# A change to a kernel

A Trainium2 kernel in Tile. Each change is traced through the code before it is run; then its result is given, and at the end why.

## The inputs

From the reference program:

~~~python
D_MODEL = 1024
BATCH = 1
SEQ = 1024
DEPTH = 2
BLOCK_Q = 128
EPS = 1e-6
NEG_INF = -1e30
ROPE_THETA = 10000.0
MLA_HEADS = 8
MLA_Q_RANK = 256
MLA_KV_RANK = 128
MLA_NOPE = 64
MLA_ROPE = 32
MLA_QK = MLA_NOPE + MLA_ROPE
MLA_V = 64
SB_HEADS = 8
SB_DIM = 64
SB_WIDTH = SB_HEADS * SB_DIM
FOX_HEADS = 16
FOX_DIM = 64
FOX_WIDTH = FOX_HEADS * FOX_DIM
D_FF = ((8 * D_MODEL // 3 + 255) // 256) * 256
EVEN_IN = MLA_Q_RANK + MLA_KV_RANK + MLA_ROPE + 3 * SB_WIDTH
EVEN_OUT = MLA_HEADS * MLA_V + SB_WIDTH
ODD_IN = 3 * FOX_WIDTH + FOX_HEADS
ODD_OUT = FOX_WIDTH
kernel_name = 'hybrid_mla_stickbreaking_fox_block'
_drawn_inputs = setup_inputs
def setup_inputs(seed: int = 0) -> dict:
    key = jax.random.key(seed)
    ks = iter(jax.random.split(key, 32))
    def dense(shape):
        return jax.random.normal(next(ks), shape, jnp.float32) * shape[0] ** -0.5
    def gain(n):
        return 1.0 + 0.1 * jax.random.normal(next(ks), (n,), jnp.float32)
    x = jax.random.normal(next(ks), (BATCH, SEQ, D_MODEL), jnp.float32)
    offsets = jax.random.randint(next(ks), (BATCH, 1), 0, SEQ, dtype=jnp.int32)
    positions = (offsets + jnp.arange(SEQ, dtype=jnp.int32)[None, :]).astype(jnp.int32)
    return {
        'x': x,
        'positions': positions,
        'l0_attn_norm': gain(D_MODEL),
        'l0_w_in': dense((D_MODEL, EVEN_IN)),
        'l0_mla_q_a_norm': gain(MLA_Q_RANK),
        'l0_mla_w_q_up': dense((MLA_Q_RANK, MLA_HEADS * MLA_QK)),
        'l0_mla_kv_a_norm': gain(MLA_KV_RANK),
        'l0_mla_w_kv_up': dense((MLA_KV_RANK, MLA_HEADS * (MLA_NOPE + MLA_V))),
        'l0_mla_q_norm': gain(MLA_QK),
        'l0_mla_k_norm': gain(MLA_QK),
        'l0_w_o': dense((EVEN_OUT, D_MODEL)),
        'l0_ffn_norm': gain(D_MODEL),
        'l0_w_gate': dense((D_MODEL, D_FF)),
        'l0_w_up': dense((D_MODEL, D_FF)),
        'l0_w_down': dense((D_FF, D_MODEL)),
        'l1_attn_norm': gain(D_MODEL),
        'l1_w_in': dense((D_MODEL, ODD_IN)),
        'l1_fox_f_bias': 3.0 + 0.5 * jax.random.normal(next(ks), (FOX_HEADS,), jnp.float32),
        'l1_fox_q_norm': gain(FOX_DIM),
        'l1_fox_k_norm': gain(FOX_DIM),
        'l1_w_o': dense((ODD_OUT, D_MODEL)),
        'l1_ffn_norm': gain(D_MODEL),
        'l1_w_gate': dense((D_MODEL, D_FF)),
        'l1_w_up': dense((D_MODEL, D_FF)),
        'l1_w_down': dense((D_FF, D_MODEL)),
    }
def setup_inputs(seed=0):
    import zlib
    import numpy as np
    out = dict(_drawn_inputs(seed))
    spreads = {}
    factors = {'l0_mla_q_a_norm': 5.447,
     'l0_mla_kv_a_norm': 3.097,
     'l0_mla_q_norm': 4.685,
     'l0_mla_k_norm': 4.721,
     'l1_attn_norm': 2.751,
     'l1_fox_q_norm': 5.196,
     'l1_fox_k_norm': 5.103}
    for name, (base, spread) in spreads.items():
        noise = np.random.default_rng([zlib.crc32(name.encode()), seed]).standard_normal(out[name].shape)
        drawn = base * np.exp(spread * noise) if base else spread * noise
        out[name] = __import__('jax').numpy.asarray(drawn.astype(out[name].dtype))
    for name, factor in factors.items():
        out[name] = (out[name] * factor).astype(out[name].dtype)
    return out
~~~

## The kernel

This version passes the check below. Parts that the changes do not touch are left out, as marked.

~~~python
import math
from contextlib import ExitStack
import numpy as np
import concourse.bass as bass
import concourse.tile as tile
from concourse import mybir
F32 = mybir.dt.float32
F32R = mybir.dt.float32r
BF16 = mybir.dt.bfloat16
I32 = mybir.dt.int32
AF = mybir.ActivationFunctionType
ALU = mybir.AluOpType
AX = mybir.AxisListType
PSUM = bass.MemoryType.PSUM
DRAM = bass.MemoryType.DRAM
P = 128
T = 1024
H = 512
EPS = 1e-6
NEG = -1e30
NB = T // P
VW = 65
DOWN = (3, 3, 3, 2)
ORDER = (1, 6, 5, 7, 2, 4, 3)
MU = (62, 2, 2)
BUFS = {"b4": 28, "TA": 3, "TB": 3, "C": 6, "hA": 2, "hB": 2, "r1": 1, "U2": 1, "U3": 1, "rs0": 1, "rs1": 1, "raw": 6, "S": 3, "wo": 5,
        "M": 2, "m8": 2, "mr": 2, "rd": 2, "rr": 2}
BANKS = {"pa": 2, "pb": 2, "pc": 2, "pd": 2}
AR = {"Sm": ("pa", "pb", "pc"), "sm": ("pa", "pb", "pc"), "St": ("pa", "pb", "pc")}
LAG = 12
RLAG = 7
MOFF = 56
PRE = 2
AMD = {(6, 0), (7, 0)}
FGT = 7
LATE = (0,)
PESQ = (0, 16)
EB4 = 3
SQT = "C"
VPRE = 6
GA = {0: (0, 2), 8: (0, 2), 16: (0, 1, 2, 3), 24: (0, 2)}
ROT = {"f": 2, "m": 2}
HK0 = (63, 70, 80)
HK1 = (127, 134, 144)
RINGS = {"T": ("TA", "TB"), "mt": ("S", "TB"), "hl": ("hA", "hB"), "hm": ("hA",), "s": ("hB", "b4"), "m": ("hA", "b4", "hB", "b4"), "f": ("hA", "b4", "hB", "b4"),
         "Ex": ("TA", "TB", "b4"), "Ey": ("TA", "TB", "raw"), "Ez": ("TA", "raw", "TB", "S"), "Eb": ("TA", "b4", "TB", "b4"),
         "ba": ("pa",), "bb": ("pb",), "bc": ("pc",), "pm": ("pd",), "mu": ("pc",), "Ss": ("pa", "pb"),
         **AR}
MAGIC = 12582912.0
PI_A, PI_B, PI_C = 6.28125, 1.9350051879882812e-3, 3.0199159819567529e-7
CST = {}
# ... lines 52 to 56 left out
CSTW = _off
CSTP = CST["ceil"][1]
class Steps:
    def __init__(self, gen, n, each):
        self.gen, self.due, self.each = gen, {}, each
        self.steps = range(0, n)
    def run(self, t):
        if t == self.steps[-1]:
            for _ in self.gen:
                pass
        elif t % self.each == 0:
            next(self.gen, None)
class Heads:
    def __init__(self, k, ph, n, lag, first, second, load, vsrc, oS, hooks={}, keep=False):
        self.hooks, self.keep = hooks, keep
        self.k, self.ph, self.n, self.lag, self.first, self.second, self.load = k, ph, n, lag, first, second, load
        self.vsrc, self.oS = vsrc, oS
        self.st, self.fix, self.due, self.ob = {}, {}, {}, {}
        self.steps = range(-3, n * NB + lag + 8 + 2 * RLAG)
    def later(self, k, f, *args):
        self.due.setdefault(self.step + k, []).append((f, args))
    def run(self, t):
        self.step = t
        k, n, st = self.k, self.n, self.st
        h, b = divmod(t + 3, NB)
        if h < n and b == 0:
            st[h] = {"h": h, "s": self}
            self.load(self, st[h], 0)
        if h < n and b == 6:
            self.load(self, st[h], 1)
        g, c = divmod(t - self.lag + VPRE, NB)
        if 0 <= g < n and c == 0 and g % 2 == 0:
            self.v = k.loadv(self.vsrc, g // 2)
        g, c = divmod(t - self.lag, NB)
        if 0 <= g < n and c == 0:
            if g % 2 == 0:
                self.o = [k.tl(x, "o") for x in (("rs0", "rs1") if g // 2 % 2 else ("U2", "U3"))]
            st[g].update(v=self.v, vi=g % 2, o=self.o, oS=self.oS[g // 2])
            st.pop(g - 2, None)
        h, b = divmod(t, NB)
        if 0 <= h < n:
            self.first(st[h], (b + ROT.get(self.ph, 0)) % NB, b)
        if 0 <= g < n:
            self.second(st[g], c)
        for f, args in self.due.pop(t, ()):
            f(*args)
        if t in self.hooks:
            self.hooks[t]()
def drive(*streams):
    at = min(s.steps[0] + o for s, o in streams)
    end = max(s.steps[-1] + o for s, o in streams)
    for t in range(at, end + 1):
        for s, o in streams:
            if t - o in s.steps:
                s.run(t - o)
    assert not any(s.due for s, _ in streams)
class Trunk:
    def __init__(self, tc, I, out):
        self.tc, self.nc, self.I, self.out = tc, tc.nc, I, out
        self.turn = {}
        self.rings = dict(RINGS)
    def tl(self, tag, name, shape=(P, H), dt=F32):
        if tag in self.rings:
            tag = self.ring(tag)
        return self.big.tile(list(shape), dt, name=name, tag=tag, bufs=BUFS[tag])
    def ring(self, name):
        tags = self.rings[name]
        self.turn[name] = n = self.turn.get(name, -1) + 1
        self.last = tags[n % len(tags)]
        return self.last
    def hl(self, name, shape=(P, 2, H), dt=F32R, ring="hl"):
        return self.tl(ring, name, shape, dt)
    def bank(self, name, shape=(P, H), ring="St"):
        return self.ps.tile(list(shape), F32, name=name, tag=self.ring(ring), bufs=BANKS[self.last])
    def split(self, hi, lo, src, sign=1.0):
        nc = self.nc
        if sign == 1.0:
            nc.scalar.activation(hi, src, AF.Copy)
            nc.vector.tensor_tensor(lo, src, hi.bitcast(F32), ALU.subtract)
        else:
            nc.scalar.activation(hi, src, AF.Copy, scale=sign)
            nc.vector.scalar_tensor_tensor(lo, src, sign, hi.bitcast(F32), ALU.mult, ALU.subtract)
    def add(self, o, a, b, pool=False):
        (self.nc.gpsimd if pool else self.nc.vector).tensor_tensor(o, a, b, ALU.add)
    def gadd(self, o, a, b, op):
        return self.nc.gpsimd.tensor_tensor(o, a, b, op)
    def load(self, dst, src):
        return self.nc.sync.dma_start(dst, src)
    def constants(self, es):
        tc, nc, I = self.tc, self.nc, self.I
        cp = self.cp
        c = cp.tile([P, CSTP], F32, name="cst")
        self.load(c, I["cst"][:, 0:CSTP])
        m = self.hl("cstm", (P, CSTW - CSTP), F32)
        self.load(m, I["cst"][:, CSTP:CSTW])
        self.c = lambda n: c[:, CST[n][0]:CST[n][1]]
        def cm(n):
            return m[:, CST[n][0] - CSTP:CST[n][1] - CSTP]
        self.ident = self.c("ident")
        self.identb = cp.tile([P, P], BF16, name="identb")
        nc.vector.tensor_copy(self.identb, self.ident)
        self.ceil = self.c("ceil")
        self.zi = cp.tile([P, H], F32, name="zi")
        nc.vector.memset(self.zi, 0.0)
        nc.vector.tensor_copy(self.zi[:, H - P:H], self.ident)
        self.maskk = cp.tile([P, 2 * P], BF16, name="maskkb")
        nc.vector.tensor_copy(self.maskk, cm("maskk"))
        self.maskq = cp.tile([P, P], BF16, name="maskqb")
        nc.vector.tensor_scalar(self.maskq, self.ceil, 0.0, None, ALU.min)
        self.blk = cp.tile([P, 2, 32], F32R, name="blkr")
        nc.vector.tensor_copy(self.blk, cm("blk").rearrange("p (a b) -> p a b", a=2))
        self.rblk = cp.tile([P, 32], F32R, name="rblkr")
        nc.vector.tensor_copy(self.rblk, cm("rblk"))
        self.kblk = cp.tile([P, 32], F32R, name="kblkr")
        nc.vector.tensor_copy(self.kblk, cm("kblk"))
        self.oner = cp.tile([P, P], F32R, name="oner")
        nc.vector.tensor_scalar(self.oner, self.ident, 0.0, 1.0, ALU.mult, ALU.add)
        self.one = self.oner.bitcast(F32)
        self.eps = cp.tile([P, 1], F32, name="eps")
        nc.vector.memset(self.eps, EPS)
        g = cp.tile([P, I["gains"].shape[1]], F32, name="gains")
        self.load(g, I["gains"])
        self.g = g
        self.gq = cp.tile([P, 3], F32, name="gq")
        nc.vector.tensor_scalar(self.gq[:, 0:2], g[:, 35:37], 96 ** -0.5, None, ALU.mult)
        nc.vector.tensor_scalar(self.gq[:, 2:3], g[:, 39:40], 0.125, None, ALU.mult)
        self.gn = cp.tile([P, 2], F32, name="gn")
        nc.vector.tensor_scalar(self.gn[:, 0:1], self.gq[:, 2:3], -1.0, None, ALU.mult)
        nc.vector.tensor_scalar(self.gn[:, 1:2], g[:, 40:41], -1.0, None, ALU.mult)
        self.half = cp.tile([P, P], F32R, name="halfr")
        nc.vector.tensor_copy(self.half, cm("half"))
        self.dr = es.enter_context(tc.tile_pool(name="dram", bufs=1, space=DRAM))
    def rstd(self, out, ps, n, tag="T"):
        nc = self.nc
        rows = ps.shape[0]
        y = self.tl(tag, "y", ps.shape)
        out = y if out is None else out
        t = self.tl(tag, "t", ps.shape)
        nc.scalar.activation(y, ps, AF.Abs_reciprocal_sqrt, bias=self.eps[0:rows], scale=1.0 / n)
        nc.vector.scalar_tensor_tensor(t, y, -0.5 / n, y, ALU.mult, ALU.mult)
        nc.vector.scalar_tensor_tensor(t, ps, n * EPS, t, ALU.add, ALU.mult)
        nc.vector.scalar_tensor_tensor(out, t, 1.5, y, ALU.add, ALU.mult)
        return out
    def xadds(self, xa, xb):
        X11, X12, X21, X22 = xa[0], xa[1], xb[0], xb[1]
        T1 = self.tl("T", "T1")
        self.gadd(T1, X12, X11, ALU.subtract)
        T2 = self.tl("T", "T2")
        self.gadd(T2, X22, T1, ALU.subtract)
        T3 = X12
        self.gadd(T3, X22, X12, ALU.subtract)
        T4 = self.tl("T", "T4")
        self.gadd(T4, T2, X21, ALU.subtract)
        return (1, X11), (6, T2), (5, T1), (7, T3), (2, X21), (4, T4), (3, X22)
    def xprep(self, X, i, xa, xb):
        self.xsplit(X, i, self.xadds(xa, xb))
    def xsplit(self, X, i, parts):
        for n, s in parts:
            t = self.tl("b4", "xo", (P, 2, H), F32R)
            X[n, i] = t
            self.split(t[:, 0], t[:, 1], s)
    def pair(self, w, nk, X, evac, first=None, acc=None):
        nc = self.nc
        raw = []
        for b in range(4):
            t = self.tl("raw", "raw", (P, 4, P))[:, 0:nk]
            self.load(t, w[:, b])
            raw.append(t)
        A11, A12, A21, A22 = raw
        def s(name):
            return self.tl("S", name, (P, 4, P))[:, 0:nk]
        S1 = s("S1")
        self.gadd(S1, A21, A22, ALU.add)
        S2 = s("S2")
        self.gadd(S2, S1, A11, ALU.subtract)
        S3 = s("S3")
        self.gadd(S3, A11, A21, ALU.subtract)
        S4 = s("S4")
        self.gadd(S4, A12, S2, ALU.subtract)
        A = {}
        src = {1: A11, 6: S2, 5: S1, 7: S3, 2: A12, 4: A22, 3: S4}
        for n in ORDER:
            t = self.tl("hl" if first and n in ORDER[5:] else "wo", "wo", (P, 2, 4, P), F32R)
            self.split(t[:, 0, 0:nk], t[:, 1, 0:nk], src[n], -1.0 if n == 4 else 1.0)
            A[n] = t
        if first or acc is None:
            r1 = self.tl("r1", "r1")
            U2 = self.tl("U2", "U2")
            U3 = self.tl("U3", "U3")
        if first:
            return self.kmajor(A, X, first, evac, r1, U2, U3)
        ba, bb, bc = [self.bank(n, ring=n) for n in ("ba", "bb", "bc")]
        def prod(n, bank, first):
            m = 0
            for k in range(nk):
                for a, b in ((0, 0), (0, 1), (1, 0)):
                    nc.tensor.matmul(bank, A[n][:, a, k], X[n, k][:, b], start=first and m == 0,
                                     stop=m == 3 * nk - 1, skip_group_check=True)
                    m += 1
        if acc is not None:
            r = {}
            def plus(ti, hf, bank):
                if (ti, hf) not in r:
                    r[ti, hf] = acc(ti, hf)
                nc.vector.tensor_tensor(r[ti, hf], bank, r[ti, hf], ALU.add)
            prod(1, ba, True)
# ... lines 263 to 268 left out
            plus(1, 1, bc)
            prod(7, bb, False)
            plus(1, 1, bb)
            evac(1, 1, r[1, 1])
            prod(2, ba, False)
            plus(0, 0, ba)
            evac(0, 0, r[0, 0])
            prod(4, bb, False)
            plus(1, 0, bb)
            evac(1, 0, r[1, 0])
            prod(3, bc, False)
            plus(0, 1, bc)
            evac(0, 1, r[0, 1])
            return
        prod(1, ba, True)
        nc.scalar.copy(r1, ba)
        prod(6, bb, True)
        nc.vector.tensor_tensor(U2, bb, r1, ALU.add)
        prod(5, bc, True)
        prod(7, bb, False)
        nc.vector.tensor_tensor(U3, bb, r1, ALU.add)
        prod(2, ba, False)
        evac(0, 0, ba, None)
        evac(1, 1, bc, U3)
        prod(4, bb, False)
        evac(1, 0, bb, r1)
        prod(3, bc, False)
        evac(0, 1, bc, U2)
    def kmajor(self, A, X, ks, evac, r1, U2, U3):
        nc = self.nc
        bank = {n: self.bank(f"P{n}", ring=r) for n, r in
                ((1, "ba"), (6, "bb"), (5, "bc"), (7, "bb"), (2, "ba"), (4, "pm"), (3, "bc"))}
        for m, k in enumerate(ks):
            for n in ORDER:
                for i, (a, b) in enumerate(((0, 0), (0, 1), (1, 0))):
                    nc.tensor.matmul(bank[n], A[n][:, a, k], X[n, k][:, b], start=m == 0 and i == 0,
                                     stop=m == len(ks) - 1 and i == 2, skip_group_check=True)
        nc.scalar.copy(r1, bank[1])
        nc.vector.tensor_tensor(U2, bank[6], r1, ALU.add)
        nc.vector.tensor_tensor(U3, bank[7], U2, ALU.add)
        evac(0, 0, bank[2], r1)
        evac(1, 1, bank[5], U3)
        nc.vector.tensor_tensor(U2, bank[5], U2, ALU.add)
        evac(1, 0, bank[4], U3)
        evac(0, 1, bank[3], U2)
    def emul(self, out, bank, add, m):
        nc = self.nc
        if add is None:
            nc.vector.tensor_tensor(out, bank, m, ALU.mult)
        else:
            nc.vector.tensor_tensor(out, bank, add, ALU.add)
            self.gadd(out, out, m, ALU.mult)
    def spill_hl(self, dst, hf, c, lo_pool=False, swap=False, ring="hl", gain=None):
        nc = self.nc
        t = self.hl("sp", ring=ring)
        hi, lo = (t[:, 1], t[:, 0]) if swap else (t[:, 0], t[:, 1])
        nc.scalar.activation(hi, c, AF.Copy, scale=1.0 if gain is None else gain)
        if gain is not None:
            nc.vector.scalar_tensor_tensor(lo, c, gain, hi.bitcast(F32), ALU.mult, ALU.subtract)
        elif lo_pool:
            self.gadd(lo, c, hi.bitcast(F32), ALU.subtract)
        else:
            nc.vector.tensor_tensor(lo, c, hi.bitcast(F32), ALU.subtract)
        nc.sync.dma_start(dst.rearrange("l p t -> p l t")[:, :, hf * H:(hf + 1) * H], t.bitcast(F32))
    def entry(self, gcol):
        return {"X": {}, "g": gcol, "rs": [self.tl(f"rs{h}", f"rs{h}", dt=F32R if gcol == 16 else F32) for h in range(2)], "n": 0}
    def absorb(self, e, i, x, out=None):
        if e["g"] not in LATE:
            self.squares(e, x, out)
        nc = self.nc
        q = []
        for a, k in enumerate((i, i + 4)):
            row = []
            pr = self.hl("xg2", dt=F32) if out == "hl" else None
            for h in range(2):
                c = x[a][h]
                y = pr[:, h] if out == "hl" else self.tl("C", "xg")
                gain = self.g[:, e["g"] + k:e["g"] + k + 1]
                if 2 * a + h in GA[e["g"]]:
                    nc.scalar.activation(y, c, AF.Copy, scale=gain)
                else:
                    nc.vector.tensor_scalar(y, c, gain, None, ALU.mult)
                row.append(y)
            q.append(row)
        self.xprep(e["X"], i, q[0], q[1])
        if e["g"] in LATE:
            self.squares(e, x, out)
        if i == 3:
            self.norms(e)
    def squares(self, e, x, out):
        nc = self.nc
        for a in range(2):
            for h in range(2):
                first = e["n"] < 2
                pe = e["g"] in PESQ
                sq = e["rs"][h] if first and not pe else self.tl(SQT if out is True else "T", "sq")
                nc.scalar.activation(sq, x[a][h], AF.Square)
                if pe:
                    if e["n"] == 0:
                        e["pm"] = self.bank("pmr", ring="pm")
                    nc.tensor.matmul(e["pm"][64 * h:64 * h + 64], self.one[:, 0:64], sq, start=first, stop=e["n"] > 13,
                                     skip_group_check=True)
                elif not first:
                    self.add(e["rs"][h], e["rs"][h], sq)
                e["n"] += 1
    def eps_rows(self, e):
        nc = self.nc
        for h in range(2):
            v = self.tl("T", "ev", (64, H))
            nc.vector.tensor_scalar(v, e["pm"][64 * h:64 * h + 64], EPS / 1024, EPS * EPS, ALU.mult, ALU.add)
            t = e["rs"][h]
            nc.scalar.copy(t[0:64], v)
            nc.vector.tensor_tensor(t[64:P], v, t[0:64].bitcast(F32), ALU.subtract)
    def from_eps(self, em):
        nc = self.nc
        out = []
        for h in range(2):
            pm = self.bank("pme", ring="pm")
            nc.tensor.matmul(pm, self.oner, em[h], start=True, stop=True)
            n = 64 * EPS
            y = self.tl("T", "ye")
            t = self.tl("T", "te")
            nc.scalar.activation(y, pm, AF.Abs_reciprocal_sqrt, scale=1.0 / n)
            nc.vector.scalar_tensor_tensor(t, y, -0.5 / n, y, ALU.mult, ALU.mult)
            nc.vector.tensor_tensor(t, pm, t, ALU.mult)
            r = self.tl(f"rs{h}", f"rs{h}")
            nc.vector.scalar_tensor_tensor(r, t, 1.5, y, ALU.add, ALU.mult)
            out.append(r)
        return out
    def norms(self, e):
        if e["g"] == 16:
            return self.eps_rows(e)
        if e["g"] in PESQ:
            r = self.rstd(None, e["pm"], 1024)
            for h in range(2):
                for b in range(2):
                    self.nc.scalar.copy(e["rs"][h][64 * b:64 * b + 64], r[64 * h:64 * h + 64])
            return
        for h in range(2):
            t = self.hl("ahl")
            self.split(t[:, 0], t[:, 1], e["rs"][h])
            pm = self.bank("pmr", ring="pm")
            self.ssq_mm(pm, self.oner, t, True, True)
            self.rstd(e["rs"][h], pm, 1024)
    def enter(self, src, gcol):
        e = self.entry(gcol)
        for i in range(4):
            q = []
            for k in (i, i + 4):
                x = self.tl("b4" if i < EB4 else "hl", "x", (P, 2, H))
                for h in range(2):
                    self.load(x[:, h], src[k * P:(k + 1) * P, h * H:(h + 1) * H])
                q.append([x[:, 0], x[:, 1]])
            self.absorb(e, i, q, True)
        return e["X"], e["rs"]
    def sq_hl(self, c):
        nc = self.nc
        sq = self.tl("T", "sqh")
        nc.scalar.activation(sq, c, AF.Square)
        t = self.hl("sqhl")
        nc.vector.tensor_copy(t[:, 0], sq)
        self.gadd(t[:, 1], sq, t[:, 0].bitcast(F32), ALU.subtract)
        return t
    def ssq_mm(self, ps, lhsT, t, start, stop):
        nc = self.nc
        nc.tensor.matmul(ps, lhsT, t[:, 0], start=start, stop=False, skip_group_check=True)
        nc.tensor.matmul(ps, lhsT, t[:, 1], start=False, stop=stop, skip_group_check=True)
    def ssq_full(self, ps, lhsT, c, start, stop, tag="T"):
        sq = self.tl(tag, "sqf")
        self.nc.scalar.activation(sq, c, AF.Square)
        self.nc.tensor.matmul(ps, lhsT.bitcast(F32), sq, start=start, stop=stop, skip_group_check=True)
    def vtile(self, ring):
        t = self.hl("vhl", (P, 4, 2, 2, VW), ring=ring)
        for l in range(2):
            self.nc.gpsimd.memset(t[:, :, :, l, 64:VW].bitcast(F32), 1.0 - l)
        return t
    def v_rows(self, dst, hf, c):
        nc = self.nc
        pm = self.bank("pmv", (P, 4, 2, 64), ring="pm")
        for b in range(4):
            nc.tensor.transpose(pm[:, b].rearrange("p a d -> p (a d)"), c[:, b * P:(b + 1) * P], self.ident)
        t = self.vtile("hl")
        nc.scalar.activation(t[:, :, :, 0, 0:64], pm, AF.Copy)
        nc.vector.tensor_tensor(t[:, :, :, 1, 0:64], pm, t[:, :, :, 0, 0:64].bitcast(F32), ALU.subtract)
        nc.sync.dma_start(dst[:, hf * 4:hf * 4 + 4], t.bitcast(F32))
    def rope_tables(self):
        nc, I, d = self.nc, self.I, self.dr
        pos = d.tile([16, T], I32, name="posr")
# ... lines 457 to 463 left out
        for name, quarter in (("cos", 1), ("sin", 0)):
            k = self.tl("T", f"k{name}", (P, P))
            nc.vector.tensor_scalar(k, ang, 0.5 / math.pi, 0.25 * quarter, ALU.mult, ALU.add)
            nc.vector.tensor_scalar(k, k, MAGIC, None, ALU.add)
            nc.vector.tensor_scalar(k, k, MAGIC, None, ALU.subtract)
            r = self.tl("T", f"r{name}", (P, 2, P))
            r0 = r[:, 0]
# ... lines 471 to 478 left out
            sc = d.tile([2, 16, T], F32, name=f"{name}d")
# ... lines 480 to 482 left out
    def rope_load(self):
        out = []
        for sc, name in zip(self.tabs, ("cos", "sin")):
            t = self.tl("b4", name, (P, T))
            for i in range(4):
                self.load(t[32 * i:32 * i + 32], sc)
            out.append(t)
        self.cos, self.sin = out
    def rotate(self, out, src, hf):
        nc = self.nc
        sl = slice(hf * H, (hf + 1) * H)
        sw = self.tl("mt", "sw")
        nc.vector.stream_shuffle(sw, src, list(range(16, 32)) + list(range(16)))
        self.gadd(sw, sw, self.sin[:, sl], ALU.mult)
        self.gadd(out, src, self.cos[:, sl], ALU.mult)
        self.gadd(out, out, sw, ALU.add)
    def layer0_in(self):
        nc, I, tc = self.nc, self.I, self.tc
        d = self.dr
        self.mq = d.tile([6, 2, P, T], F32, name="mq")
        self.mk = d.tile([6, 2, P, T], F32, name="mk")
        self.sq = d.tile([4, 2, P, T], F32, name="sq")
        self.sk = d.tile([4, 2, P, T], F32, name="sk")
        self.vS = d.tile([8, P, NB, 2, 2, VW], F32, name="vS")
        X, rs = self.enter(I["xT"], 0)
        w = I["w0in"]
        craw = d.tile([2, P, T], F32, name="craw")
        kraw = d.tile([2, P, T], F32, name="kraw")
        def ev_raw(dst):
            def f(ti, hf, bank, add):
                c = self.tl("C", "c")
                self.emul(c, bank, add, rs[hf])
                nc.sync.dma_start(dst[ti, :, hf * H:(hf + 1) * H], c)
            return f
        def ev_hl(dst, j):
            def f(ti, hf, bank, add):
                c = self.tl("C", "c")
                self.emul(c, bank, add, rs[hf])
                self.spill_hl(dst[j + ti], hf, c)
            return f
        def ev_v(j):
            def f(ti, hf, bank, add):
                c = self.tl("C", "c")
                self.emul(c, bank, add, rs[hf])
                self.v_rows(self.vS[j + ti], hf, c)
            return f
        self.pair(w[0], 4, X, ev_raw(craw), first=(0, 1, 2, 3))
        self.rope_tables()
        self.pair(w[1], 4, X, ev_raw(kraw))
        for j in (0, 2):
            self.pair(w[2 + j // 2], 4, X, ev_hl(self.sq, j))
            if j == 0:
                self.latents(craw, kraw)
        for j in (0, 2):
            self.pair(w[4 + j // 2], 4, X, ev_hl(self.sk, j))
        for j in (0, 2):
            self.pair(w[6 + j // 2], 4, X, ev_v(4 + j))
        self.craw, self.kraw = craw, kraw
    def latents(self, craw, kraw):
        nc = self.nc
        self.nS = self.dr.tile([3, 2, P, 2, H], F32, name="nS")
        for i, n, src, gcol in ((0, 2, craw, 32), (2, 1, kraw, 34)):
            for h in range(2):
                ps = self.bank("psn", ring="pm")
                cs = []
                for k in range(n):
                    c = self.tl("C", "cs")
                    self.load(c, src[k, :, h * H:(h + 1) * H])
                    self.ssq_full(ps, self.one, c, k == 0, k == n - 1)
                    cs.append(c)
                r = self.rstd(None, ps, n * P)
                for k in range(n):
                    nc.vector.scalar_tensor_tensor(cs[k], cs[k], self.g[:, gcol + k:gcol + k + 1], r, ALU.mult, ALU.mult)
# ... lines 556 to 559 left out
        nc, I = self.nc, self.I
# ... lines 561 to 578 left out
        def normed(i, n, h):
            row = []
            for k in range(n):
                t = self.tl("b4", "n", (P, 2, H), F32R)
                self.load(t.bitcast(F32), self.nS[i + k, h])
                row.append(t)
            return row
        def up(wh, rhs):
            ps = self.bank("psu", ring="mu")
            n, m = 3 * len(rhs), 0
            for k, r in enumerate(rhs):
                for a, b in ((0, 0), (0, 1), (1, 0)):
                    nc.tensor.matmul(ps, wh(a, k), r[:, b], start=m == 0, stop=m == n - 1)
                    m += 1
            return ps
        def spread(rr, j):
            pb = self.bank("pb", ring="mu")
            nc.tensor.matmul(pb, sel[:, j], rr, start=True, stop=True)
            return pb
# ... lines 598 to 617 left out
        def place(h, which, g, us, rr):
            dst = self.mq if which == 0 else self.mk
            gq = self.gq if which == 0 else self.g[:, 37:39]
            u = us[0]
            nc.vector.tensor_scalar(u, u, gq[:, 1:2], None, ALU.mult)
            self.rotate(u, u, h)
            for n in (1, 2):
                nc.vector.scalar_tensor_tensor(us[n], us[n], gq[:, 0:1], spread(rr, n), ALU.mult, ALU.mult)
                self.spill_hl(dst[2 * g + n - 1], h, us[n], lo_pool=True, ring="hm")
            nc.vector.tensor_tensor(u, u, spread(rr, 0), ALU.mult)
            self.spill_hl(dst[4 + g], h, u, lo_pool=True, ring="hm")
# ... lines 629 to 666 left out
    def layer1_in(self, e):
        nc, I, tc = self.nc, self.I, self.tc
        d = self.dr
        self.fq = d.tile([8, 2, P, T], F32, name="fq")
        self.fk = d.tile([8, 2, P, T], F32, name="fk")
        self.vF = d.tile([8, P, NB, 2, 2, VW], F32, name="vF")
        X, em = e["X"], e["rs"]
# ... lines 674 to 699 left out
        def ev_v(j):
            def f(ti, hf, bank, add):
                c = self.tl("C", "c")
                self.emul(c, bank, add, rs[hf])
                self.v_rows(self.vF[j + ti], hf, c)
            return f
# ... lines 706 to 716 left out
    def forget(self, X, rs):
        nc, I, d = self.nc, self.I, self.dr
        self.crow = d.tile([2, 16, T], F32, name="crow")
        def ft(name, shape, dt=F32):
            return self.tl("T", name, shape, dt)
        wf = self.tl("T", "wf", (P, 8, 16))
# ... lines 723 to 725 left out
        self.split(wh[:, :, 0:16], wh[:, :, 32:48], wf)
        def mm(ps, n, base, start, stop):
            for k in range(4):
                for b in range(2):
                    nc.tensor.matmul(ps, wh[:, base + k], X[n, k][:, b], start=start and k == 0 and b == 0,
                                     stop=stop and k == 3 and b == 1, skip_group_check=True)
# ... lines 732 to 740 left out
        fz = d.tile([16, T], F32, name="fz")
        flog = d.tile([16, T], F32, name="flog")
# ... lines 743 to 754 left out
        nc.scalar.activation(e, e, AF.Exp, scale=-1.0)
# ... lines 756 to 759 left out
        nc.scalar.activation(u, l, AF.Exp, scale=-1.0)
# ... lines 761 to 764 left out
        last = self.cp.tile([16, 1], F32, name="flast")
        ncr = d.tile([16, T], F32, name="ncr")
# ... lines 767 to 779 left out
        hl = ft("fchl", (P, 2, P), F32R)
        self.split(hl[:, 0], hl[:, 1], g)
        for i in range(2):
            nc.sync.dma_start(self.crow[i].rearrange("h (b t) -> (h b) t", b=NB), hl[:, i].bitcast(F32))
    def operand(self, name, lo, hi):
        t = self.tl("b4", name, (P, T), F32R)
        self.load(t[0:64].bitcast(F32), lo)
        self.load(t[64:P].bitcast(F32), hi)
        return t
    def loadv(self, src, j):
        v = []
        for b in range(0, NB, 3):
            n = min(3, NB - b)
            t = self.tl("b4", "v", (P, 3, 2, 2, VW), F32R)[:, 0:n]
            self.load(t.bitcast(F32), src[j, :, b:b + n])
            v.append(t)
        return v
    def fixed(self, s, name, h, row):
        key = (name, h % 4)
        if key not in s.fix:
            t = self.tl("b4", f"{name}{key[1]}", (P, T), F32R)
            n = P - row
            self.nc.vector.tensor_scalar(t[row:P], self.one[0:n, 0:1].broadcast_to([n, T]), 0.0, None, ALU.mult)
            s.fix[key] = t
            return t, True
        return s.fix[key], False
# ... lines 806 to 825 left out
    def mla_load(self, s, a, part):
# ... lines 827 to 830 left out
        for n, src, m in ((("QH", self.mq, 0), ("KH", self.mk, 0)) if part == 0 else
# ... lines 832 to 835 left out
            self.load(t[0:64].bitcast(F32), src[h // 2, m, r])
            self.load(t[64:96].bitcast(F32), src[4 + h // 4, m, rr])
            o[n] = t
        if part == 0:
# ... lines 840 to 843 left out
    def chunks(self, w):
        for hf in range(1 + (w > H)):
            c0 = hf * H
            c1 = min(c0 + H, w)
            yield hf, c0, c1, min(T, -(-c1 // 256) * 256)
    def scores_max(self, a, i, b):
# ... lines 850 to 853 left out
        M = a["M"]
        lhs, rhs = a["max"]
        for hf, c0, c1, e1 in self.chunks(w):
            S = self.bank("Sm", ring="Sm")
# ... lines 858 to 861 left out
            if diag:
                nc.tensor.matmul(S[:, n - P:n], self.identb, self.maskq, start=False, stop=True, skip_group_check=True)
            m = i + 4 * hf
            nc.vector.tensor_reduce(M[:, m:m + 1], S[:, 0:n], AX.X, ALU.max)
        if b == NB - 1:
# ... lines 867 to 869 left out
            mr = self.tl("mr", "mr", (NB, P), F32R)
            nc.scalar.copy(mr, pt)
            nc.scalar.dma_start(a["mrow"].bitcast(F32), mr.bitcast(F32))
    def softmax_block(self, a, j):
        nc = self.nc
        q0 = j * P
        for hf in range(q0 // H, 2):
# ... lines 877 to 880 left out
            S = self.bank("St", ring="St")
# ... lines 882 to 886 left out
            if diag:
                w = q0 + P - s
                nc.tensor.matmul(S[:, o:o + w], self.identb, self.maskk[:, 2 * P - w:2 * P], start=False, stop=True,
                                 skip_group_check=True)
            E = self.tl("T", "E")
            nc.scalar.activation(E[:, o:H], S[:, o:H], AF.Exp)
            t = self.hl("p", ring=a["s"].ph)
            ph, pl = t[:, 0], t[:, 1]
            nc.scalar.activation(ph[:, o:H], S[:, o:H], AF.Exp)
            nc.vector.tensor_tensor(pl[:, o:H], E[:, o:H], ph[:, o:H].bitcast(F32), ALU.subtract)
            a["s"].later(2, self.pv, a, j, hf, o, ph, pl)
    def pv(self, a, j, hf, o, ph, pl):
        nc = self.nc
        if j == 0 and hf == 0:
            a["O"] = [self.bank(f"O{h}", ring="pm") for h in range(2)]
        v = a["v"][j // 3][:, j % 3, a["vi"]]
        last = j == 4 * hf + 3
        for m, (l, p) in enumerate(((0, ph), (1, ph), (0, pl))):
            nc.tensor.matmul(a["O"][hf][0:VW, o:H], v[:, l], p[:, o:H], start=j == 0 and m == 0,
                             stop=last and m == 2, skip_group_check=True)
        if last:
            self.finish(a, hf)
    def finish(self, a, hf):
# ... lines 910 to 913 left out
        if a["s"].ph == "s":
            nc.scalar.copy(o[r:r + 64], O[0:64])
            if a["vi"] == 1:
                nc.sync.dma_start(a["oS"][:, cols], o)
            return
        if hf == 0:
            a["dn"] = self.tl("b4", "dn", (P, T))
        nc.scalar.copy(a["dn"][64:65, cols], O[64:65])
        nc.vector.tensor_copy(o[r:r + 64], O[0:64])
        if hf == 0:
            return
        if a["vi"] == 0:
            a["s"].rd = self.dr.tile([2, T], F32, name="rd", tag="rd", bufs=2)
# ... lines 927 to 931 left out
    def invert(self, a, rc):
        nc = self.nc
        self.tc.keep_in_program_order(nc.vector.reciprocal(rc, rc))
        rr = self.dr.tile([2, T], F32, name="rr", tag="rr", bufs=2)
        nc.gpsimd.dma_start(rr.rearrange("a (p k) -> p a k", k=NB), rc)
        rb = self.tl("b4", "rb", (P, T))
        for i in range(2):
            nc.gpsimd.dma_start(rb[64 * i:64 * i + 64], rr[i].unsqueeze(0).broadcast_to([64, T]))
        a["s"].later(RLAG, self.scale, a, rb)
    def scale(self, a, rb):
        nc = self.nc
        for hf in range(2):
            o = a["o"][hf]
            self.gadd(o, o, rb[:, hf * H:(hf + 1) * H], ALU.mult)
            if a["s"].keep and a["h"] == a["s"].n - 1:
                continue
            nc.gpsimd.dma_start(a["oS"][:, hf * H:(hf + 1) * H], o)
    def stick_load(self, s, a, part):
        if part:
            return
        h = a["h"]
        r = slice((h % 2) * 64, (h % 2) * 64 + 64)
        q, k = self.sq[h // 2], self.sk[h // 2]
        a.update(QA=self.operand("QA", q[0, r], q[1, r]),
                 KA=self.operand("KA", k[0, r], k[0, r]),
                 KB=self.operand("KB", k[1, r], k[1, r]), A={}, At={})
    def atile(self, a, i):
        n, o = {7: (0, 0), 6: (1, 0), 0: (1, 7), 5: (2, 0), 1: (2, 6), 4: (3, 0), 2: (3, 5), 3: (4, 0)}[i]
        if n not in a["At"]:
            a["At"][n] = self.tl("b4", f"A{n}", (P, T))
        a["A"][i] = a["At"][n][:, o * P:(o + i + 1) * P]
        return a["A"][i]
    def stick_block(self, a, i, b):
# ... lines 965 to 967 left out
        A = self.atile(a, i)
        om = {}
        for hf, c0, c1, e1 in self.chunks(w):
            S = self.bank("Sz", ring="Ss")
            for t, n in ((a["KA"], 0), (a["KB"], 1)):
                nc.tensor.matmul(S[:, 0:e1 - c0], a["QA"][:, i * P:(i + 1) * P], t[:, c0:e1], start=n == 0,
                                 stop=n == 1, skip_group_check=True)
            nc.scalar.activation(A[:, c0:c1], S[:, 0:c1 - c0], AF.Sigmoid, scale=0.125)
            om[hf] = self.tl("TA", "om")
            nc.scalar.activation(om[hf][:, 0:c1 - c0], S[:, 0:c1 - c0], AF.Sigmoid, scale=-0.125)
        up = None
        for hf, c0, c1, e1 in reversed(list(self.chunks(w))):
            R = self.tl("C", "R")
# ... lines 981 to 990 left out
    def stick_out(self, a, j):
        nc = self.nc
        for hf in range(j // 4, 2):
            S = self.bank("Sa", ring="Ss")
            i0 = max(j, 4 * hf)
            o = (i0 - 4 * hf) * P
            for i in range(i0, 4 * hf + 4):
                nc.tensor.transpose(S[:, (i - 4 * hf) * P:(i - 4 * hf + 1) * P], a["A"][i][:, j * P:(j + 1) * P],
                                        self.ident)
            t = self.hl("p", ring=a["s"].ph)
            ph, pl = t[:, 0], t[:, 1]
            self.split(ph[:, o:H], pl[:, o:H], S[:, o:H])
            a["s"].later(1, self.pv, a, j, hf, o, ph, pl)
    def out_x(self, X, oS, i, last=None):
        q = []
        for k in (2 * i, 2 * i + 1):
            if last is not None and k % 2:
                q.append(last)
                continue
            x = self.tl("b4", "o2", (P, T))
            self.load(x, oS[k])
            q.append((x[:, 0:H], x[:, H:T]))
        self.xprep(X, i, q[0], q[1])
    def out_proj(self, w, X, res, dst, e, order):
        nc = self.nc
        for p in range(4):
            got = {}
            def place(ti, hf):
                return slice((p + 4 * ti) * P, (p + 4 * ti + 1) * P), slice(hf * H, (hf + 1) * H)
            def start(ti, hf):
                if ti not in got:
                    got[ti] = self.hl("res", dt=F32)
                r = got[ti][:, hf]
                self.load(r, res[place(ti, hf)])
                return r
            def done(ti, hf, r):
                nc.sync.dma_start(dst[place(ti, hf)], r)
                got[ti, hf] = r
            def f(ti, hf, bank, add):
                r = start(ti, hf)
                if add is not None:
                    self.gadd(r, r, add, ALU.add)
                nc.vector.tensor_tensor(r, bank, r, ALU.add)
                done(ti, hf, r)
            if p == 0:
                self.pair(w[p], 4, X, f, first=order)
            else:
                self.pair(w[p], 4, X, done, acc=start)
            self.absorb(e, p, [[got[t, h] for h in range(2)] for t in range(2)])
    def ffn(self, l, e, src, dst, nxt):
        nc, I = self.nc, self.I
        hS = self.dr.tile([22, P, T], F32, name=f"hS{l}")
        X, rs = e["X"], e["rs"]
        wg, wu = I[f"w{l}g"], I[f"w{l}u"]
        early = []
        def hadds(i):
            q = []
            for k in (2 * i, 2 * i + 1):
                t = self.hl("hld", dt=F32)
                self.load(t.rearrange("p a b -> p (a b)"), hS[k])
                q.append((t[:, 0], t[:, 1]))
            return self.xadds(*q)
        for i in range(11):
            s2 = {}
            def fg(ti, hf, bank, add):
                c = self.tl("C", "s")
                self.emul(c, bank, add, rs[hf])
                nc.scalar.activation(c, c, AF.Silu)
                self.gadd(c, c, rs[hf], ALU.mult)
                s2[ti, hf] = c
            def fu(ti, hf, bank, add):
                s = s2[ti, hf]
                if add is None:
                    nc.vector.tensor_tensor(s, bank, s, ALU.mult)
                else:
                    u = self.tl("T", "u")
                    nc.vector.tensor_tensor(u, bank, add, ALU.add)
                    self.gadd(s, s, u, ALU.mult)
                nc.sync.dma_start(hS[2 * i + ti, :, hf * H:(hf + 1) * H], s)
            self.pair(wg[i], 4, X, fg, first=i == 0 and (0, 1, 2, 3))
            if i == 10:
                for k in range(PRE):
                    early.append(hadds(k))
            self.pair(wu[i], 4, X, fu)
        acc = {}
        base = 0
        for c, nk in enumerate(DOWN):
            X = {}
            for i in range(nk):
                self.xsplit(X, i, early.pop(0) if early else hadds(base + i))
            end = c == len(DOWN) - 1
            for p in range(4):
                got = {}
                def place(ti, hf):
                    return slice((p + 4 * ti) * P, (p + 4 * ti + 1) * P), slice(hf * H, (hf + 1) * H)
                def start(ti, hf):
                    key = (p, ti, hf)
                    if c == 0:
                        if p == 0 or (p == 1 and ti == 0):
                            acc[key] = self.tl("C", "acc")
                        else:
                            if (p, ti, 1 - hf) not in acc:
                                acc[p, ti] = self.tl("b4", "acc2", (P, 2, H))
                            acc[key] = acc[p, ti][:, hf]
                        self.load(acc[key], src[place(ti, hf)])
                    return acc[key]
                def done(ti, hf, r):
                    if end:
                        nc.sync.dma_start(dst[place(ti, hf)], r)
                        got[ti, hf] = r
                def f(ti, hf, bank, add):
                    r = start(ti, hf)
                    if add is not None:
                        self.gadd(r, r, add, ALU.add)
                    nc.vector.tensor_tensor(r, bank, r, ALU.add)
                    done(ti, hf, r)
                if p == 0:
                    self.pair(I[f"w{l}d{c}"][p], nk, X, f, first=tuple(range(nk)))
                else:
                    self.pair(I[f"w{l}d{c}"][p], nk, X, done, acc=start)
                if end and nxt is not None:
                    self.absorb(nxt, p, [[got[t, h] for h in range(2)] for t in range(2)], "hl")
            base += nk
    def run(self):
        tc, nc, I = self.tc, self.nc, self.I
        with ExitStack() as es:
            self.cp = es.enter_context(tc.tile_pool(name="const", bufs=1))
            self.big = es.enter_context(tc.tile_pool(name="big", bufs=1))
            self.ps = es.enter_context(tc.tile_pool(name="psum", bufs=1, space=PSUM))
            self.constants(es)
            d = self.dr
            self.rows = d.tile([4, T], F32, name="rows")
            nc.sync.dma_start(self.rows, I["rows"])
            oS = d.tile([8, P, T], F32, name="oS0")
            x1 = d.tile([T, T], F32, name="x1")
            x2 = d.tile([T, T], F32, name="x2")
            x3 = d.tile([T, T], F32, name="x3")
            oS1 = d.tile([8, P, T], F32, name="oS1")
            self.layer0_in()
            X = {}
            m = Heads(self, "m", 8, LAG, self.scores_max, self.softmax_block, self.mla_load, self.vS, oS, {
                HK0[0]: lambda: self.out_x(X, oS, 2), HK0[1]: lambda: self.out_x(X, oS, 3), HK0[2]: lambda: self.out_x(X, oS, 0)},
                True)
            drive((Steps(self.mla_up(), MU[0], MU[1]), MU[2]),
                  (Heads(self, "s", 8, 8, self.stick_block, self.stick_out, self.stick_load, self.vS[4:8], oS[4:8]), 0),
                  (m, MOFF))
            self.out_x(X, oS, 1, m.o)
            e = self.entry(8)
            self.out_proj(I["w0o"], X, I["xT"], x1, e, (2, 3, 0, 1))
            n = self.entry(16)
            self.ffn(0, e, x1, x2, n)
            self.layer1_in(n)
            X = {}
            m = Heads(self, "f", 16, LAG, self.scores_max, self.softmax_block, self.fox_load, self.vF, oS1, {
                HK1[0]: lambda: self.out_x(X, oS1, 0), HK1[1]: lambda: self.out_x(X, oS1, 1),
                HK1[2]: lambda: self.out_x(X, oS1, 2)}, True)
            drive((m, 0))
            self.out_x(X, oS1, 3, m.o)
            e = self.entry(24)
            self.out_proj(I["w1o"], X, x2, x3, e, (0, 1, 2, 3))
            self.ffn(1, e, x3, self.out, None)
def _pairs(W, tiles, kt1, kt2):
    ks1 = np.concatenate([np.arange(k * P, (k + 1) * P) for k in kt1])
    ks2 = np.concatenate([np.arange(k * P, (k + 1) * P) for k in kt2])
    out = np.empty((len(tiles), P, 4, len(kt1), P), W.dtype)
    for i, (c1, c2) in enumerate(tiles):
        for b, (c, ks) in enumerate(((c1, ks1), (c1, ks2), (c2, ks1), (c2, ks2))):
            out[i, :, b] = W[ks][:, c].reshape(len(kt1), P, P).transpose(1, 0, 2)
    return out
def _cols(start):
    return np.arange(start, start + P)
def _constants():
    c = np.zeros((P, CSTW), np.float32)
    def put(n, a):
        c[:, CST[n][0]:CST[n][1]] = a.reshape(P, -1)
# ... lines 1166 to 1178 left out
def layouts(a):
    W = {k: np.asarray(v) for k, v in a.items()}
    o = {"xT": np.ascontiguousarray(W["x"][0].T), "positions": W["positions"], "cst": _constants(),
         "rows": np.repeat(np.array([[1.0], [1.0], [-1.0], [0.0]], np.float32), T, 1)}
    lo, hi = [0, 1, 2, 3], [4, 5, 6, 7]
    kr = np.tile(np.arange(384, 416), 4)
    tiles = [(_cols(0), _cols(128)), (_cols(256), kr)]
    tiles += [(_cols(416 + 256 * i), _cols(416 + 256 * i + 128)) for i in range(6)]
    o["w0in"] = _pairs(W["l0_w_in"], tiles, lo, hi)
    nope = np.concatenate([np.arange(96 * h, 96 * h + 64) for h in range(8)])
    rope = np.concatenate([np.arange(96 * h + 64, 96 * h + 96) for h in range(8)])
# ... lines 1190 to 1192 left out
    o["wkvup"] = np.ascontiguousarray(W["l0_mla_w_kv_up"][:, np.concatenate([kn, kn + 64])])
    o["w1in"] = _pairs(W["l1_w_in"], [(_cols(256 * i), _cols(256 * i + 128)) for i in range(12)], lo, hi)
    o["w1f"] = np.ascontiguousarray(W["l1_w_in"][:, 3072:3088].reshape(8, P, 16).transpose(1, 0, 2))
    out_tiles = [(_cols(P * p), _cols(P * (p + 4))) for p in range(4)]
    for l in range(2):
        o[f"w{l}o"] = _pairs(W[f"l{l}_w_o"], out_tiles, [0, 2, 4, 6], [1, 3, 5, 7])
        ff = [(_cols(256 * i), _cols(256 * i + 128)) for i in range(11)]
        o[f"w{l}g"] = _pairs(W[f"l{l}_w_gate"], ff, lo, hi)
        o[f"w{l}u"] = _pairs(W[f"l{l}_w_up"], ff, lo, hi)
        b = 0
        for c, nk in enumerate(DOWN):
            o[f"w{l}d{c}"] = _pairs(W[f"l{l}_w_down"], out_tiles, [2 * (b + i) for i in range(nk)],
                                    [2 * (b + i) + 1 for i in range(nk)])
            b += nk
    g = np.zeros((P, 42), np.float32)
    def tall(n):
        return W[n].reshape(-1, P).T
# ... lines 1210 to 1212 left out
    for c, n in ((35, "l0_mla_q_norm"), (37, "l0_mla_k_norm")):
        g[:, c] = np.tile(W[n][:64], 2)
        g[:, c + 1] = np.tile(W[n][64:], 4)
    g[:, 39], g[:, 40] = np.tile(W["l1_fox_q_norm"], 2), np.tile(W["l1_fox_k_norm"], 2)
# ... lines 1217 to 1225 left out
def kernel(**inputs):
    import concourse.bacc as _bacc
    from concourse.bass_utils import run_bass_kernel_spmd as _run
    nc = _bacc.Bacc("TRN2", target_bir_lowering=False, num_devices=1)
    arrays, I = {}, {}
    for name, a in layouts(inputs).items():
        arrays[f"in_{name}_dram"] = a
        I[name] = nc.dram_tensor(f"in_{name}_dram", a.shape, mybir.dt.from_np(a.dtype), kind="ExternalInput").ap()
    out = nc.dram_tensor("out_0_dram", (T, T), F32, kind="ExternalOutput").ap()
# ... lines 1235 to 1239 left out
~~~

## The check

Each version is built for the chip and then run in the instruction-level simulator with its race detector on. The run must end, and the outputs must be finite and agree with the reference within bounds. A version can fail by a data race, a semaphore race, a deadlock, NaN or inf, wrong values, a read of memory that it has not written, or a refusal by the build. The simulator fills memory that was never written with NaN and refuses most reads of bytes that still belong to an earlier tile. Tile gives a tile its slot at its first write; tiles of one tag take their slots in the order in which the code first writes them, while other ready work may be reordered; a deadlock over slots is found when the kernel is built.

## Change 1, to the kernel above

~~~diff
--- before.py
+++ after.py
@@ -128,8 +128,17 @@
         return self.tl(ring, name, shape, dt)
     def bank(self, name, shape=(P, H), ring="St"):
         return self.ps.tile(list(shape), F32, name=name, tag=self.ring(ring), bufs=BANKS[self.last])
-    def split(self, hi, lo, src, sign=1.0):
-        nc = self.nc
+    def split(self, hi, lo, src, sign=1.0, ps=False):
+        nc = self.nc
+        if ps:
+            nc.scalar.activation(hi, src, AF.Copy, scale=sign)
+            b = self.bank("hp", tuple(src.shape), ring="pm")
+            nc.scalar.copy(b, hi.bitcast(F32))
+            if sign == 1.0:
+                nc.vector.tensor_tensor(lo, src, b, ALU.subtract)
+            else:
+                nc.vector.scalar_tensor_tensor(lo, src, sign, b, ALU.mult, ALU.subtract)
+            return
         if sign == 1.0:
             nc.scalar.activation(hi, src, AF.Copy)
             nc.vector.tensor_tensor(lo, src, hi.bitcast(F32), ALU.subtract)
@@ -208,14 +217,14 @@
         T4 = self.tl("T", "T4")
         self.gadd(T4, T2, X21, ALU.subtract)
         return (1, X11), (6, T2), (5, T1), (7, T3), (2, X21), (4, T4), (3, X22)
-    def xprep(self, X, i, xa, xb):
-        self.xsplit(X, i, self.xadds(xa, xb))
-    def xsplit(self, X, i, parts):
+    def xprep(self, X, i, xa, xb, ps=False):
+        self.xsplit(X, i, self.xadds(xa, xb), ps)
+    def xsplit(self, X, i, parts, ps=False):
         for n, s in parts:
             t = self.tl("b4", "xo", (P, 2, H), F32R)
             X[n, i] = t
-            self.split(t[:, 0], t[:, 1], s)
-    def pair(self, w, nk, X, evac, first=None, acc=None):
+            self.split(t[:, 0], t[:, 1], s, ps=ps)
+    def pair(self, w, nk, X, evac, first=None, acc=None, ps=False):
         nc = self.nc
         raw = []
         for b in range(4):
@@ -237,7 +246,7 @@
         src = {1: A11, 6: S2, 5: S1, 7: S3, 2: A12, 4: A22, 3: S4}
         for n in ORDER:
             t = self.tl("hl" if first and n in ORDER[5:] else "wo", "wo", (P, 2, 4, P), F32R)
-            self.split(t[:, 0, 0:nk], t[:, 1, 0:nk], src[n], -1.0 if n == 4 else 1.0)
+            self.split(t[:, 0, 0:nk], t[:, 1, 0:nk], src[n], -1.0 if n == 4 else 1.0, ps)
             A[n] = t
         if first or acc is None:
             r1 = self.tl("r1", "r1")
@@ -332,7 +341,7 @@
         nc.sync.dma_start(dst.rearrange("l p t -> p l t")[:, :, hf * H:(hf + 1) * H], t.bitcast(F32))
     def entry(self, gcol):
         return {"X": {}, "g": gcol, "rs": [self.tl(f"rs{h}", f"rs{h}", dt=F32R if gcol == 16 else F32) for h in range(2)], "n": 0}
-    def absorb(self, e, i, x, out=None):
+    def absorb(self, e, i, x, out=None, ps=False):
         if e["g"] not in LATE:
             self.squares(e, x, out)
         nc = self.nc
@@ -350,7 +359,7 @@
                     nc.vector.tensor_scalar(y, c, gain, None, ALU.mult)
                 row.append(y)
             q.append(row)
-        self.xprep(e["X"], i, q[0], q[1])
+        self.xprep(e["X"], i, q[0], q[1], ps)
         if e["g"] in LATE:
             self.squares(e, x, out)
         if i == 3:
@@ -1035,8 +1044,8 @@
             if p == 0:
                 self.pair(w[p], 4, X, f, first=order)
             else:
-                self.pair(w[p], 4, X, done, acc=start)
-            self.absorb(e, p, [[got[t, h] for h in range(2)] for t in range(2)])
+                self.pair(w[p], 4, X, done, acc=start, ps=True)
+            self.absorb(e, p, [[got[t, h] for h in range(2)] for t in range(2)], ps=True)
     def ffn(self, l, e, src, dst, nxt):
         nc, I = self.nc, self.I
         hS = self.dr.tile([22, P, T], F32, name=f"hS{l}")
@@ -1077,7 +1086,7 @@
         for c, nk in enumerate(DOWN):
             X = {}
             for i in range(nk):
-                self.xsplit(X, i, early.pop(0) if early else hadds(base + i))
+                self.xsplit(X, i, early.pop(0) if early else hadds(base + i), True)
             end = c == len(DOWN) - 1
             for p in range(4):
                 got = {}
@@ -1105,11 +1114,11 @@
                     nc.vector.tensor_tensor(r, bank, r, ALU.add)
                     done(ti, hf, r)
                 if p == 0:
-                    self.pair(I[f"w{l}d{c}"][p], nk, X, f, first=tuple(range(nk)))
+                    self.pair(I[f"w{l}d{c}"][p], nk, X, f, first=tuple(range(nk)), ps=True)
                 else:
-                    self.pair(I[f"w{l}d{c}"][p], nk, X, done, acc=start)
+                    self.pair(I[f"w{l}d{c}"][p], nk, X, done, acc=start, ps=True)
                 if end and nxt is not None:
-                    self.absorb(nxt, p, [[got[t, h] for h in range(2)] for t in range(2)], "hl")
+                    self.absorb(nxt, p, [[got[t, h] for h in range(2)] for t in range(2)], "hl", ps=True)
             base += nk
     def run(self):
         tc, nc, I = self.tc, self.nc, self.I
~~~

### Trace

1. The diff, hunk by hunk.
- `split` gains `ps`: ScalarE writes `hi`, ScalarE copies `hi.bitcast(F32)` into a new PSUM tile "hp" of shape `src.shape` from ring "pm" (tag `pd`, 2 banks), and VectorE forms `lo` from `src` and that tile.
- `xprep`, `xsplit`, `pair` pass `ps` down to `split`.
- `absorb` passes `ps` to `xprep`.
- `out_proj`: `ps=True` on `pair` for p = 1..3 and on every `absorb` (gcol 8 and 24).
- `ffn`: `ps=True` on the `xsplit` of each DOWN chunk, on both `pair` calls, and on `absorb(nxt, ...)` (gcol 16).

2. Are the operands legal? "hp" is F32, shape (128, 512) from `xsplit` or (128, nk, 128) with nk = 4, 3, 2 from `pair`: 2048, 2048, 1536 and 1024 bytes per partition, each within one bank. The Trainium skill, page "PSUM — Partial Sum Buffer", states that ScalarE may write PSUM in 4-byte dtypes and that a VectorE instruction may take at most one tensor input from PSUM. With `ps=True` the `src` in `xsplit` comes from tags "T", "C" or `hl`; the `src` in `pair` comes from "raw" or "S". All are SBUF. The one `split` with a PSUM source, in `stick_out`, keeps `ps=False`. Each new VectorE instruction therefore has exactly one PSUM input.

3. Who writes "hp" before it is read, and are the values kept? `nc.scalar.copy(b, hi.bitcast(F32))` writes the whole tile, since `hi` is `t[:, 0]` or `t[:, 0, 0:nk]`, the same shape as `src`. Its ScalarE neighbour before it is the activation that writes `hi`, a tracked read after write. `scale=sign` with 1.0 is the form `spill_hl` writes out as `scale=1.0`. An fp32 copy returns `hi`, so `lo = sign*src - hi` as before.

4. Do the new writes disturb accumulation? The same page states that ScalarE writes neither set nor clear the written-bits. The printed matmul users of `pd` open with `start=True`: `ssq_mm(pm, self.oner, t, True, True)`, `bank[4]` with `start=m == 0 and i == 0`, "pmr" with `start=first`, "pme", "psn" with `k == 0`, and the O banks of `pv` with `start=j == 0 and m == 0`. No PSUM space is added: `BANKS` stays 2+2+2+2 = 8. What changes is the number of tiles that pass through the two `pd` slots.

5. `out_proj`, layer 0, gcol 8. `PESQ = (0, 16)` excludes 8, so `squares` takes no bank. p = 0: `pair(first=order)` has `ps=False`; `kmajor` holds P4 in `pd` until `evac(1, 0, bank[4], U3)`. `absorb` then cycles seven "hp" tiles, each written by ScalarE and freed by one VectorE read. p = 1..3: seven "hp" in `pair`, with `ba, bb, bc` on `pa`, `pb`, `pc`, then seven in `absorb`. At i = 3, `norms` takes two "pmr" tiles after the last "hp". No tile of `pd` lives across a later first write of `pd` on which its release depends. The closing lines of `finish` are partly left out and are not judged here. Gcol 24 follows the same path.

6. `ffn` DOWN chunks, p = 0 with `ps=True`. Code order: 7·nk "hp" in `xsplit` (21, 21, 21, 14), seven in `pair`, then P4 in `kmajor`. P4 is first written after all of them and needs one slot. Can P4's wait block its own producers? Its producers are the "hp" splits, which come earlier in tag order and release on their own VectorE reads. For p = 1 the seven "hp" follow P4, which is released by an evacuation that does not need them. For c = 0..2 the chain is acyclic.

7. Last chunk of layer 0, c = 3, `absorb(nxt, ...)` with gcol 16. Here 16 is in `PESQ` and not in `LATE`, so `squares` runs first and at `e["n"] == 0` takes `e["pm"] = self.bank("pmr", ring="pm")`. It accumulates for n = 0..15 (`start=first` for n < 2, `stop=e["n"] > 13`) and is read by `eps_rows` at i = 3. It holds one `pd` slot from p = 0 to the end of p = 3. Order of first writes on `pd`: P4, pmr, 7 hp (absorb 0), 7 hp (pair 1), 7 hp (absorb 1), 7+7 for p = 2, 7+7 for p = 3: 49 "hp" tiles while pmr lives.

8. Does that deadlock? P4 and pmr take both slots; the first hp waits for P4. P4 is released by `evac(1, 0, ...)`, which precedes `absorb` in the data flow, as `got[1, 0]` is set there. From then on one slot is free and the 49 tiles pass one at a time: ScalarE copy, VectorE read, release, next. Is there ever a need for three live `pd` tiles? In p ≥ 1 `pair` has no `first`, so no P4 is taken; `hp` n+1 is not needed to release `hp` n. At i = 3, `norms` returns `eps_rows(e)`, which takes "T" tiles only. Two slots suffice, with the splits serialised.

9. Can the release of an hp wait on an SBUF slot that needs a later hp? The VectorE read writes `lo` in tile `t`, whose slot was given at the write of `hi`, before the copy into hp. So once hp is written, its reader lacks only `src`, which `hi` already consumed. The remaining question is `hi` waiting for a slot. With `"wo": 5` and no `first`, seven A tiles are needed: the sixth (n = 4) waits for A[1], released by `prod(1)` and needing only splits 1 and the X tiles, all earlier in `pd` order. The seventh waits for A[6], likewise. The `xo` tiles in "b4" during absorb wait on `acc2` and old X tiles, released by work earlier in program order. The new `pd` edges all point from earlier code to later code, and every wait on a slot is for a tile whose readers precede it, except pmr, which has its own slot.

10. One suspicion remains: tag order makes `hp` of pair p+1 wait behind the `hp` of absorb p. Absorb p needs the results of pair p only, and its `xo` slots. At c = 3, "b4" holds 14 X tiles, 5 `acc2` tiles and up to 7 new `xo` per p: 26 after p = 0. At p = 1 seven more would make 33 against 28, less freed tiles. Recount: the 14 X tiles of c = 3 live until pair 3; `acc2` for (1,1) frees during absorb 1's reads, giving 14 + 4 + 7 = 25 live and 3 free slots for absorb 1's seven `xo`. The fourth `xo` must wait for `acc2` (2,·), freed in absorb 2, or an X tile, freed in pair 3.

11. This corrects step 9. Before the change those `xo` splits could be deferred while pairs 2 and 3 ran. Now the fourth `hi` of absorb 1 waits for a "b4" slot; its hp precedes in tag order the hp of pair 2; pair 2's `lo` weights need those; `acc2` (2,·) and all X tiles are freed only after pair 2. The deferred splits keep T4 in "T" (T2 and T1 were already consumed), and the gcol 16 squares on `T` matter too: `out == "hl"` puts `sq` in "T" (6 slots), which absorb 1's T1, T2, T4 leave room in. So the old schedule could free `acc2` and X; the new one closes a cycle.

12. The same count in `out_proj`: 28 X tiles fill "b4" and live until pair 3 (X[1, k] until its `prod`). Absorb 0's first `xo` needs a slot that only pair 3 frees, while pair 1's hp stand behind absorb 0's hp in `pd` order. That cycle comes first in the program, in layer 0, on every schedule.

13. Forecast: operands, values and space hold; the first writes of `pd` chain absorb 0's splits ahead of pair 1's, and "b4" is full until pair 3. A slot deadlock should be found at build, first in `out_proj`, again in the last DOWN chunk.

Verdict before the run: it deadlocks (chance of passing: 6 in 100).

### Result

The version deadlocked.

~~~text
DeadlockException: Deadlock detected!
Tile raw_6956 (needed by I-6957, InstDMACopy from kernel.py::153) is waiting for a slot of tag 'raw' (without tag= or offset=, a tile's tag is its name) of pool 'big' (bufs=6); all of that tag's slots are held by raw_6731, raw_6733, raw_6737, raw_6950, raw_6952, raw_6954.
Tile S4_6745 (needed by I-6746, InstTensorTensor from kernel.py::151) is waiting for a slot of tag 'S' of pool 'big' (bufs=3); all of that tag's slots are held by S1_6739, S2_6741, S3_6743.
Tile wo_6772 (needed by I-6773, InstActivation from kernel.py::134) is waiting for a slot of tag 'wo' (without tag= or offset=, a tile's tag is its name) of pool 'big' (bufs=5); all of that tag's slots are held by wo_6747, wo_6752, wo_6757, wo_6762, wo_6767.
Tile xo_6696 (needed by I-6697, InstActivation from kernel.py::134) is waiting for a slot of tag 'b4' of pool 'big' (bufs=28); all of that tag's slots are held by xo_6152, xo_6155, xo_6158, xo_6161, xo_6164, xo_6167, xo_6170, xo_6326, xo_6329, xo_6332, xo_6335, xo_6338, xo_6341, xo_6344, xo_6459, xo_6462, xo_6465, xo_6468, xo_6471, xo_6474, xo_6477, xo_6497, xo_6500, xo_6503, xo_6506, xo_6509, xo_6512, xo_6515.
Tile res_7235 (needed by I-7236, InstDMACopy from kernel.py::153) is waiting for a slot of tag 'hB' of pool 'big' (bufs=2); all of that tag's slots are held by res_6797, res_7016.
Tile res_7240 (needed by I-7241, InstDMACopy from kernel.py::153) is waiting for a slot of tag 'hA' of pool 'big' (bufs=2); all of that tag's slots are held by res_6802, res_7021.
If the tiles on a line above must be live at the same time, raise bufs= for their tag or give some of them another tag.
  line 1244, in kernel: with tile.TileContext(nc, schedule_with_timeline_sim=True) as tc:
~~~

## Trying a fix

Step 12 found it. `xo_6696` is absorb 0's first split; the 28 `b4` holders are `out_proj`'s X tiles. Pair 1, with `wo_6747` to `wo_6767` held and `wo_6772` waiting, has its "hp" tiles queued behind absorb 0's. Step 11 names the twin in DOWN. Both `absorb` calls need the cure.

~~~diff
--- before.py
+++ after.py
@@ -1046,5 +1046,5 @@
             else:
                 self.pair(w[p], 4, X, done, acc=start, ps=True)
-            self.absorb(e, p, [[got[t, h] for h in range(2)] for t in range(2)], ps=True)
+            self.absorb(e, p, [[got[t, h] for h in range(2)] for t in range(2)], ps=p == 3)
     def ffn(self, l, e, src, dst, nxt):
         nc, I = self.nc, self.I
@@ -1119,5 +1119,5 @@
                     self.pair(I[f"w{l}d{c}"][p], nk, X, done, acc=start, ps=True)
                 if end and nxt is not None:
-                    self.absorb(nxt, p, [[got[t, h] for h in range(2)] for t in range(2)], "hl", ps=True)
+                    self.absorb(nxt, p, [[got[t, h] for h in range(2)] for t in range(2)], "hl", ps=p == 3)
             base += nk
     def run(self):
~~~

Absorbs 0 to 2 take no "hp", so their splits can wait for `b4` without holding back a later pair. Absorb 3's seven follow pair 3, whose products free the old X tiles. In `out_proj`, 21 pair tiles, seven absorb tiles and two "pmr" then pass in order; in the last DOWN chunk of layer 0 one slot stays beside "pmr". The remaining risk is a cycle through left-out code or the early `xsplit` tiles. A pass is likely. Chance of passing: 87 in 100.

The patched version passed the check.

The pass confirms that `ps=p == 3` breaks the cycle at build and that no further fault shows in the simulator; the patched version was not run on a chip. The patch cures the fault and adds no order. It gives up the "hp" route for 21 of the 28 splits in each patched `absorb` series, two in `out_proj` and one in DOWN. The hunk in `ffn` was not run alone, so its need is not proven.

## Why change 1 failed

Tiles of one tag are first written in the order of the code, as the check states. A stage that takes a tile of such a tag can therefore not be put off behind a later stage that takes one too. Before the change `absorb`'s splits took no `pd` tile, so nothing of `pair` stood behind them in `pd` order while they waited for 'b4'. The message has no line for tag `pd`: the "hp" tiles of pair 1 wait for their turn, not for a slot. That link is read from the code and the order rule, and the pass bears it out.

On a chip. The build stops while the instructions are being ordered, so no program exists and nothing reaches a chip.

The trace in hindsight. Step 12 decided it.

Step 5 is incomplete: its sentence "No tile of `pd` lives across" looks at `pd` alone and closes `out_proj` without asking whether `xo` gets its 'b4' slot. Step 9's "released by work earlier in program order" and "every wait on a slot is for a tile whose readers precede it" are false: `xo` waits on tiles that later pairs and absorbs read, up to p = 3; step 11 withdrew them. Step 10's "14 + 4 + 7 = 25" holds: with `out == "hl"` the gains read (1,1) into `pr`, which leaves 14 X tiles, 4 `acc2` tiles for p = 2 and 3, and the 7 `xo` of absorb 0. By that count step 8's "the 49 tiles pass one at a time" is false: they stop at the fourth `xo` of absorb 1. No run showed this second cycle on its own; the patched version keeps "hp" there for absorb 3 alone, which follows pair 3.

To carry over. When a change makes several stages take tiles of one shared tag, check whether an earlier-written stage was only schedulable by being deferred until a full tag drained. Where the work that frees its slot needs a later tile of the shared tag, tag order forces the stage ahead of that work.
